# A change to a kernel

A Trainium2 kernel in raw Bass. Each change is traced through the code before it is run; then its result is given, and at the end why.

## The inputs

From the reference program:

~~~python
D_MODEL = 1024
BATCH = 1
SEQ = 1024
DEPTH = 1
CTX_LEN = 256
GRID_W = 64
N_MOD = 9
EPS = 1e-6
D_FF = 2816
ATTN_HEADS = 8
ATTN_KV_HEADS = 2
HEAD_DIM = 64
ROPE_AXIS_DIM = HEAD_DIM // 2
ROPE_THETA = 10000.0
BLOCK_Q = 128
GLA_HEADS = 4
GLA_DK = 64
GLA_DV = 128
GLA_RANK = 16
GLA_GATE_NORM = 16.0
GLA_CHUNK = 64
ATTN_Q_W = ATTN_HEADS * HEAD_DIM
ATTN_KV_W = ATTN_KV_HEADS * HEAD_DIM
GLA_K_W = GLA_HEADS * GLA_DK
GLA_V_W = GLA_HEADS * GLA_DV
N_BRANCH = 2
IN_SIZES = (ATTN_Q_W, ATTN_KV_W, ATTN_KV_W, GLA_K_W, GLA_K_W, GLA_V_W, GLA_V_W, 2 * GLA_RANK, N_BRANCH * D_MODEL)
IN_SPLITS = tuple(int(v) for v in np.cumsum(IN_SIZES)[:-1])
IN_WIDTH = int(sum(IN_SIZES))
kernel_name = "hybrid_gqa_gla_macaron_dit_layer"
_drawn_inputs = setup_inputs
def setup_inputs(seed: int = 0) -> dict:
    key = jax.random.key(seed)
    ks = jax.random.split(key, 19)
    def nrm(k, shape, scale):
        return jax.random.normal(k, shape, jnp.float32) * scale
    D = D_MODEL
    return {
        "x": nrm(ks[0], (BATCH, SEQ, D), 1.0),
        "c": nrm(ks[1], (BATCH, D), 1.0),
        "ctx": nrm(ks[2], (BATCH, CTX_LEN, D), 1.0),
        "c_ctx": nrm(ks[3], (D,), 1.0),
        "w_mod": nrm(ks[4], (DEPTH, D, N_MOD * D), 0.5 * D ** -0.5),
        "b_mod": nrm(ks[5], (DEPTH, N_MOD * D), 0.02),
        "g_norm": 1.0 + nrm(ks[6], (DEPTH, 3, D), 0.02),
        "w_ffn_up": nrm(ks[7], (DEPTH, 2, D, 2 * D_FF), D ** -0.5),
        "w_ffn_down": nrm(ks[8], (DEPTH, 2, D_FF, D), D_FF ** -0.5),
        "w_in": nrm(ks[9], (DEPTH, D, IN_WIDTH), D ** -0.5),
        "g_q": 1.0 + nrm(ks[10], (DEPTH, HEAD_DIM), 0.02),
        "g_k": 1.0 + nrm(ks[11], (DEPTH, HEAD_DIM), 0.02),
        "w_decay": nrm(ks[12], (DEPTH, 2, GLA_RANK, GLA_K_W), GLA_RANK ** -0.5),
        "b_decay": nrm(ks[13], (DEPTH, 2, GLA_K_W), 0.1),
        "g_gla": 1.0 + nrm(ks[14], (DEPTH, GLA_DV), 0.02),
        "w_branch": nrm(ks[15], (DEPTH, N_BRANCH, ATTN_Q_W, D), ATTN_Q_W ** -0.5),
        "b_gate": nrm(ks[16], (DEPTH, N_BRANCH * D), 0.1),
        "w_out": nrm(ks[17], (DEPTH, D, D), D ** -0.5),
        "g_final": 1.0 + nrm(ks[18], (D,), 0.02),
    }
def setup_inputs(seed=0):
    import zlib
    import numpy as np
    out = dict(_drawn_inputs(seed))
    spreads = {}
    factors = {'ctx': 5.422,
     'c_ctx': 4.585,
     'b_mod': 3.422,
     'g_norm': 8.0,
     'g_q': 8.0,
     'g_k': 8.0,
     'w_decay': 2.808,
     'b_decay': 8.0,
     'g_gla': 8.0,
     'b_gate': 8.0,
     'g_final': 2.904}
    for name, (base, spread) in spreads.items():
        noise = np.random.default_rng([zlib.crc32(name.encode()), seed]).standard_normal(out[name].shape)
        drawn = base * np.exp(spread * noise) if base else spread * noise
        out[name] = __import__('jax').numpy.asarray(drawn.astype(out[name].dtype))
    for name, factor in factors.items():
        out[name] = (out[name] * factor).astype(out[name].dtype)
    return out
~~~

## The kernel

This version passes the check below. Parts that the changes do not touch are left out, as marked.

~~~python
from contextlib import ExitStack
import concourse.bass as bass
from concourse import mybir
import numpy as np
F32 = mybir.dt.float32
F32R = mybir.dt.float32r
I32 = mybir.dt.int32
ALU = mybir.AluOpType
ACT = mybir.ActivationFunctionType
AX_X = mybir.AxisListType.X
P = 128
D = 1024
KT = D // P
SEQ = 1024
CTX = 256
TOK = SEQ + CTX
# ... lines 17 to 19 left out
GLA_HEADS, DK, DV = 4, 64, 128
# ... lines 21 to 26 left out
ALL = LAT + [(1024, 256)]
# ... lines 28 to 35 left out
PANEL0 = 2
CHUNK = 128
N_CHUNKS = TOK // CHUNK
LAT_CHUNKS = SEQ // CHUNK
def shape_constants():
    c = np.zeros((P, N_CONST, P), np.float32)
    i = np.arange(P)
    c[i, K_ID, i] = 1
    c[:, K_ONES] = 1
    c[:, K_BLK] = (i[:, None] // HD == i[None, :] // HD)
    c[i, K_PERM, i ^ (HD // 2)] = 1
    for n in range(N_LEVELS):
        half = CHUNK >> (n + 1)
        same = i[:, None] // (2 * half) == i[None, :] // (2 * half)
        other = (i[:, None] // half) != (i[None, :] // half)
        c[:, K_MASK + n] = same & other
    return c.reshape(P, N_CONST * P)
def rope_tables():
    axis = HD // 2
    freqs = np.float32(ROPE_THETA) ** (-np.arange(0, axis, 2, dtype=np.float32) / np.float32(axis))
    t = np.arange(SEQ)
    row, col = (t // GRID_W).astype(np.float32), (t % GRID_W).astype(np.float32)
    ang = np.concatenate([row[:, None] * freqs, col[:, None] * freqs], axis=-1).astype(np.float32)
    d = np.arange(P)
    sign = np.where(d % HD < HD // 2, -1, 1).astype(np.float32)
    cos, sin = np.cos(ang).T, np.sin(ang).T
    return np.stack([cos[d % axis], sin[d % axis] * sign[:, None]]).astype(np.float32)
def build(nc, x, c, ctx_in, c_ctx, w_mod, b_mod, g_norm, w_ffn_up, w_ffn_down, w_in, g_q, g_k,
          w_decay, b_decay, g_gla, w_branch, b_gate, w_out, g_final, consts, rope, out):
    stack = ExitStack()
    base = 16512
    def at(name, kb, shape, dt=F32):
        return nc.alloc_sbuf_tensor_at(name, [P, *shape], dt, offset=base + int(kb * 1024))
    def sem(name):
        return stack.enter_context(nc.semaphore(name))
    h0 = at("h0", 0, [KT, TOK])
# ... lines 72 to 77 stand in the diff
    wh, wl = at("wh", 148, [2, 1024], F32R), at("wl", 156, [2, 1024], F32R)
    silu_a = at("silu_a", 164, [3, 512])
    prod = at("prod", 170, [2, 512])
    sq = at("sq", 174, [2, 512])
    rstd = at("rstd", 178, [TOK])
    cols_a, cols_b = at("cols_a", 183, [P]), at("cols_b", 183.5, [16])
    modv = at("modv", 184, [72, 2])
    coef = at("coef", 184.75, [3, KT, 2])
    gates = at("gates", 185, [3, KT, 2])
    silu_c = at("silu_c", 185.25, [KT, 2])
    cst = at("cst", 185.5, [N_CONST, P])
    vec_a, vec_b = at("vec_a", 193, [P]), at("vec_b", 193.5, [P])
    norm_t = at("norm_t", 193, [2, 512])
    y_rows = at("y_rows", 104, [2, D])
    h1 = at("h1", 40, [KT, SEQ])
    n1h, n1l = at("n1h", 0, [KT, SEQ], F32R), at("n1l", 72, [KT, SEQ], F32R)
    hidh1, hidl1 = at("hidh1", 120, [2, SEQ], F32R), at("hidl1", 128, [2, SEQ], F32R)
    y_fin = at("y_fin", 0, [KT, SEQ])
    eps = cols_b[:, B_ROWS:B_ROWS + 1]
    ident = cst[:, K_ID, :]
    ones = cst[:, K_ONES, :]
    psum = stack.enter_context(nc.psum_tensor("psum", [P, 8 * 512], F32))
    ps = [psum[:, 512 * i:512 * (i + 1)] for i in range(8)]
    raw_loaded = [sem("raw_loaded0"), sem("raw_loaded1")]
    panel_split = sem("panel_split")
    panel_used = sem("panel_used")
    vec_loaded = sem("vec_loaded")
    const_loaded = sem("const_loaded")
    rows_loaded = [sem(f"rows_loaded{i}") for i in range(TOK // P)]
    cols_ready = sem("cols_ready")
    cols_copied = sem("cols_copied")
    turned = sem("turned")
    turn_evac_v, turn_evac_s = sem("turn_evac_v"), sem("turn_evac_s")
    silu_c_done = sem("silu_c_done")
    mod_loaded = [sem(f"mod_loaded{i}") for i in range(3)]
    mod_product = sem("mod_product")
    mod_copied, mod_turned = sem("mod_copied"), sem("mod_turned")
    mod_evac = sem("mod_evac")
    coef_done = sem("coef_done")
    out_stored = [sem("out_stored0"), sem("out_stored1")]
    fin_turned, fin_evac_v, fin_evac_s = sem("fin_turned"), sem("fin_evac_v"), sem("fin_evac_s")
    def split_panel(dve, p, n=1024):
        q, par = p
        dve.wait_ge(raw_loaded[par], 16 * q)
        dve.wait_ge(panel_used, 2 * q + par - 1)
        nc.vector.tensor_copy(wh[:, par, 0:n], raw[:, par, 0:n]).then_inc(panel_split, 1)
        dve.wait_ge(panel_split, 4 * q + 2 * par + 1)
        nc.vector.tensor_tensor(wl[:, par, 0:n], raw[:, par, 0:n], wh[:, par, 0:n].bitcast(F32),
                                ALU.subtract).then_inc(panel_split, 1)
    def pn(p):
        return (p // 2, p % 2)
    def load_panel(sp, p, dst, src):
        q, par = p
        sp.wait_ge(panel_split, 4 * q + 2 * par - 2)
        sp.dma_start(dst, src).then_inc(raw_loaded[par], 16)
    def wait_panel(pe, p):
        q, par = p
        pe.wait_ge(panel_split, 4 * q + 2 * par + 2)
    def three(pe, o, hi_w, lo_w, hi_x, lo_x, first, last):
        pe.matmul(o, hi_w, hi_x, start=first, stop=False)
        pe.matmul(o, hi_w, lo_x, start=False, stop=False)
# ... lines 139 to 144 stand in the diff
            (vec_a[A_BMOD:A_BMOD + 72, :], rows(b_mod[0])),
            (vec_a[A_GNORM:A_GNORM + 24, :], g_norm[0].rearrange("i (r c) -> (i r) c", c=P)),
            (vec_a[A_GFINAL:A_GFINAL + 8, :], rows(g_final)),
            (vec_a[A_BGATE:A_BGATE + 16, :], rows(b_gate[0])),
            (vec_a[A_C:A_C + 8, :], rows(c[0])),
            (vec_b[B_CCTX:B_CCTX + 8, :], rows(c_ctx)),
            (vec_b[B_BDEC:B_BDEC + 4, :], b_decay[0].rearrange("i (r c) -> (i r) c", c=P)),
            (vec_b[B_GGLA:B_GGLA + 1, :], g_gla),
            (vec_b[B_GQ:B_GQ + 1, 0:HD], g_q), (vec_b[B_GQ:B_GQ + 1, HD:P], g_q),
            (vec_b[B_GK:B_GK + 1, 0:HD], g_k), (vec_b[B_GK:B_GK + 1, HD:P], g_k),
        ]
        sp.dma_start(cst[:, :, :], consts.rearrange("p (n c) -> p n c", c=P)).then_inc(const_loaded, 16)
        for dst, src in vec:
            sp.dma_start(dst, src).then_inc(vec_loaded, 16)
# ... lines 159 to 171 stand in the diff
        pe.wait_ge(vec_loaded, 16 * N_VEC_DMA)
        pe.transpose(ps[7][:, 0:P], vec_a[:, :], ident).then_inc(cols_ready, 1)
        pe.transpose(ps[7][:, P:P + B_ROWS], vec_b[0:B_ROWS, :], ident[0:B_ROWS, 0:B_ROWS]).then_inc(cols_ready, 1)
        for i in range(TOK // P):
            pe.wait_ge(rows_loaded[i], 16)
            for q in range(2):
                u = 2 * i + q
                if u >= 6:
                    pe.wait_ge(turn_evac_s if q else turn_evac_v, (u - 6) // 2 + 1)
                for k in range(4):
                    mm = pe.transpose(ps[u % 6][:, k * P:(k + 1) * P],
                                      x_rows[:, i, (4 * q + k) * P:(4 * q + k + 1) * P], ident)
                mm.then_inc(turned, 1)
        pe.wait_ge(silu_c_done, 2)
        pe.wait_ge(cols_copied, 3)
        pe.wait_ge(turn_evac_v, 10)
        pe.wait_ge(turn_evac_s, 10)
    def mod_pe(pe, blocks, to_turn):
        def turn(n):
            pe.wait_ge(mod_copied, n + 1)
            for q in range(4):
                m = 4 * (n % MOD_GROUP) + q
                mm = pe.transpose(ps[3 + n // MOD_GROUP][:, 2 * m:2 * m + 2],
                                  mod_row[0:2, n % 2, q * P:(q + 1) * P], ident[0:2, 0:2])
            mm.then_inc(mod_turned, 1)
        for n in blocks:
            if n >= 2:
                pe.wait_ge(mod_copied, n - 1)
            for half in range(2):
# ... lines 201 to 207 stand in the diff
                turn(n - 2)
        for n in blocks[-2:]:
            if n in to_turn:
                turn(n)
    def mod_copy(dve, n):
        dve.wait_ge(mod_product, 2 * (n + 1))
        if n >= 2:
            dve.wait_ge(mod_turned, n - 1)
        nc.vector.tensor_copy(mod_row[0:2, n % 2, :], ps[6 + n % 2][0:2, :]).then_inc(mod_copied, 1)
    def mod_finish(dve, i):
        dve.wait_ge(mod_turned, MOD_GROUP * (i + 1))
        nc.vector.tensor_tensor(modv[:, 24 * i:24 * i + 24, :],
                                ps[3 + i][:, 0:48].rearrange("p (n s) -> p n s", s=2),
                                cols_a[:, A_BMOD + 24 * i:A_BMOD + 24 * i + 24].unsqueeze(2)
                                .to_broadcast([P, 24, 2]), ALU.add).then_inc(mod_evac, 1)
        dve.wait_ge(mod_evac, i + 1)
        nc.vector.scalar_tensor_tensor(
            coef[:, i, :, :], modv[:, 8 * (3 * i + 1):8 * (3 * i + 2), :], 1.0,
            cols_a[:, A_GNORM + 8 * i:A_GNORM + 8 * i + 8].unsqueeze(2).to_broadcast([P, 8, 2]),
            ALU.add, ALU.mult).then_inc(coef_done, 1)
        nc.vector.tensor_scalar(gates[:, i, :, :], modv[:, 8 * (3 * i + 2):8 * (3 * i + 3), :],
                                1.0 if i == 1 else 0.5, None, ALU.mult).then_inc(coef_done, 1)
    def turn_evac(nc_copy, q, done):
        for i in range(TOK // P):
            u = 2 * i + q
            nc_copy(u, h0[:, 4 * q:4 * q + 4, i * P:(i + 1) * P],
                    ps[u % 6][:, :].rearrange("p (k t) -> p k t", k=4)).then_inc(done, 1)
    def load_act(act):
        act.wait_ge(cols_copied, 3)
        nc.scalar.activation(silu_c[:, :, 0], cols_a[:, A_C:A_C + 8], ACT.Silu).then_inc(silu_c_done, 1)
        nc.scalar.activation(silu_c[:, :, 1], cols_b[:, B_CCTX:B_CCTX + 8], ACT.Silu).then_inc(silu_c_done, 1)
        def copy(u, o, i):
            act.wait_ge(turned, u + 1)
            return nc.scalar.activation(o, i, ACT.Copy)
# ... lines 242 to 286 left out
        def pe(self, pe, before=lambda c: None):
            for c, (t0, w) in enumerate(self.chunks):
                before(c)
                for k in range(KT):
                    u = c * KT + k
                    pe.wait_ge(self.sq_done, self.u0 + u + 1)
                    pe.matmul(ps[c][:, 0:w], ones, sq[:, u % 2, 0:w], start=(k == 0), stop=(k == KT - 1))\
                        .then_inc(self.sq_used, 1)
        def dve(self, dve, after=lambda u: None):
# ... lines 296 to 328 left out
    class Ffn:
# ... lines 330 to 362 left out
        def pe(self, pe):
            C = len(self.chunks)
            def body(g, last):
                for j in range(4):
                    t, half = j // 2, j % 2
                    wait_panel(pe, self.panel(g, j))
                    for c, (t0, w) in enumerate(self.chunks):
                        if j == 0:
                            self.norm.normed(pe, c)
                        pe.wait_ge(self.b_free if half else self.a_free, g * (2 * C) + (t * C + c + 1))
                        if j == 1 and c == 2:
                            pe.wait_ge(self.down_free, g * (8 * C) + self.n_down)
                        o = ps[c + 3 * half][:, 0:w]
                        for k in range(KT):
                            mm = three(pe, o, wh[:, self.slot(j), k * P:(k + 1) * P],
                                       wl[:, self.slot(j), k * P:(k + 1) * P],
                                       self.norm.hi[:, k, t0:t0 + w], self.norm.lo[:, k, t0:t0 + w],
                                       k == 0, k == KT - 1)
                        mm.then_inc(self.up_done if c < C - 1 else panel_used, 1)
                for j in range(4, 6):
                    wait_panel(pe, self.panel(g, j))
                    for n in range(4):
                        for c, (t0, w) in enumerate(self.chunks):
                            i = ((j - 4) * 4 + n) * C + c
                            if j == 4 and n == 0:
                                pe.wait_ge(self.hid_done, g * (4 * C) + 2 * (C + c) + 2)
                            pe.wait_ge(self.down_free, g * (8 * C) + (i + 1))
                            o = ps[self.down_banks[i % self.n_down]][:, 0:w]
                            for k in range(2):
                                cols = slice(k * 512 + n * P, k * 512 + (n + 1) * P)
                                mm = three(pe, o, wh[:, self.slot(j), cols], wl[:, self.slot(j), cols],
                                           self.hh[:, k, t0:t0 + w], self.hl[:, k, t0:t0 + w], k == 0, k == 1)
                            mm.then_inc(self.down_done if not (n == 3 and c == C - 1) else panel_used, 1)
            self.run(pe, body)
        def wait_up(self, eng, g, t, half, c):
            C = len(self.chunks)
            if c < C - 1:
                eng.wait_ge(self.up_done, g * (4 * (C - 1)) + ((2 * t + half) * (C - 1) + c + 1))
            else:
                eng.wait_ge(panel_used, g * 6 + (self.panel0 + 2 * t + half + 1))
# ... lines 403 to 412 left out
        def dve(self, dve):
# ... lines 414 to 442 left out
            def body(g, last):
                for j in range(6):
                    if j < 4:
                        split_panel(dve, self.panel(g, j + 1))
# ... lines 447 to 450 left out
                    if j >= 4:
                        residual(g, j, (0,))
                        if not (last and j == 5):
                            split_panel(dve, self.panel(g, j + 1))
# ... lines 455 to 458 left out
    def result_pe(pe, ready):
        for i in range(SEQ // P):
            ready(pe, i)
            for q in range(2):
# ... lines 463 to 465 left out
                for k in range(4):
                    mm = pe.transpose(ps[2 + u % 6][:, k * P:(k + 1) * P],
                                      y_fin[:, 4 * q + k, i * P:(i + 1) * P], ident)
                mm.then_inc(fin_turned, 1)
# ... lines 470 to 491 left out
    vtok = at("vtok", 80, [N_CHUNKS, GLA_HEADS * DV])
# ... lines 493 to 495 left out
    last = at("last", 152, [4, N_CHUNKS])
    elast = at("elast", 152.5, [4, N_CHUNKS])
# ... lines 498 to 542 left out
    saved = [sem(f"saved{i}") for i in range(4)]
    h_saved = sem("h_saved")
    def win_sp(sp, panel0, ffn0, norm):
        w = w_in[0].rearrange("(k p) n -> p k n", p=P)
        for i, (col, width, _, _) in enumerate(win):
            p = panel0 + i
            load_panel(sp, pn(p), raw[:, p % 2, 0:KT * width].rearrange("p (k n) -> p k n", k=KT),
# ... lines 550 to 553 left out
    def win_pe(pe, panel0, norm):
        u = 0
        for i, (_, m, chunks, _) in enumerate(win):
            p = panel0 + i
            wait_panel(pe, pn(p))
            for c, (t0, w) in enumerate(chunks):
# ... lines 560 to 563 left out
                for k in range(KT):
                    cols = slice(k * m, (k + 1) * m)
                    mm = three(pe, ps[u % 8][0:m, 0:w], wh[:, p % 2, cols], wl[:, p % 2, cols],
                               norm.hi[:, k, t0:t0 + w], norm.lo[:, k, t0:t0 + w], k == 0, k == KT - 1)
                mm.then_inc(win_done if c < len(chunks) - 1 else panel_used, 1)
                u += 1
    def win_act(act, panel0):
        act.wait_ge(h_saved, 16)
        inner, kept = 0, sum(len(ch) for _, _, ch, _ in win[:N_KEPT])
        for u, (i, c) in enumerate(win_units):
            _, m, chunks, target = win[i]
            t0, w = chunks[c]
            if c < len(chunks) - 1:
                inner += 1
                act.wait_ge(win_done, inner)
            else:
                act.wait_ge(panel_used, panel0 + i + 1)
            src = ps[u % 8][0:m, 0:w]
            if i < N_KEPT:
                nc.scalar.activation(target(t0, w), src, ACT.Copy).then_inc(win_evac, 1)
                continue
            n = u - kept
            if n >= 4:
                act.wait_ge(saved[n % 4], 16 * (n // 4))
            if target < 4:
                nc.scalar.activation(staged[:, n % 4, :], src, ACT.Silu).then_inc(win_evac, 1)
            else:
                b = A_BGATE + target - 4
                nc.scalar.activation(staged[:, n % 4, :], src, ACT.Sigmoid, bias=cols_a[:, b:b + 1])\
                    .then_inc(win_evac, 1)
            act.wait_ge(win_evac, u + 1)
            act.dma_start(gate_dram[target, :, t0:t0 + w], staged[:, n % 4, :]).then_inc(saved[n % 4], 16)
    def win_dve(dve, panel0):
        for i, (_, width, _, _) in enumerate(win):
            if i >= 1:
                split_panel(dve, pn(panel0 + i), KT * width)
    dec_loaded = sem("dec_loaded")
    dec_zero = sem("dec_zero")
    g_abs, g_exp, g_ln = sem("g_abs"), sem("g_exp"), sem("g_ln")
    g_logit, g_min, g_la = sem("g_logit"), sem("g_min"), sem("g_la")
    g_scan = sem("g_scan")
    g_last, g_elast, g_diff, g_dexp, g_kk = sem("g_last"), sem("g_elast"), sem("g_diff"), sem("g_dexp"), sem("g_kk")
    g_vt, g_vcopy = sem("g_vt"), sem("g_vcopy")
# ... lines 607 to 615 stand in the diff
        b = [9, 8, 7, 6, 5, 4, 3, 2, 1][s]
        fs = [8, 0, 1, 2, 3, 4, 5, 6, 7]
        bs = [8, 7, 6, 5, 4, 3, 2, 1, 0]
        steps.append((0, f, None if s == 0 else fs[s - 1], fs[s]))
        steps.append((1, b, None if s == 0 else bs[s - 1], bs[s]))
    def gla_state_pe(pe, n_win_units):
        pe.wait_ge(win_evac, n_win_units)
        for ch in range(N_CHUNKS):
            if ch >= 2:
                pe.wait_ge(g_vcopy, ch - 1)
            for j in range(4):
                mm = pe.transpose(ps[4 + ch % 2][:, j * P:(j + 1) * P], gv_f[:, j, ch * P:(ch + 1) * P], ident)
            mm.then_inc(g_vt, 1)
        pe.wait_ge(dec_loaded, 32)
        for u, (j, c) in enumerate(dec_units):
            t0, w = ALL[c]
            if u >= 2:
                pe.wait_ge(g_min, u - 1)
            pe.matmul(ps[u % 2][:, 0:w], wdec[0:2 * RANK, j * P:(j + 1) * P], low_f[0:2 * RANK, t0:t0 + w],
                      start=True, stop=True).then_inc(g_logit, 1)
        def turn_keys(s):
            d, ch, _, _ = steps[s]
            if s >= 2:
                pe.wait_ge(g_kcopy, s - 1)
# ... lines 640 to 648 stand in the diff
            pe.wait_ge(g_kcopy, s + 1)
            if s >= 2:
                pe.wait_ge(g_state, s - 1)
            for hd in (0, 2, 1, 3):
                r = DK * (hd % 2)
                mm = pe.matmul(ps[2 + 2 * (s % 2) + hd % 2][r:r + DK, (hd // 2) * P:(hd // 2 + 1) * P],
                               ktok[:, s % 2, hd * DK:(hd + 1) * DK], vtok[:, ch, hd * DV:(hd + 1) * DV],
                               start=(hd < 2), stop=True, skip_group_check=True)
            mm.then_inc(g_ds, 1)
    def gla_state_act(act):
        for ch in range(N_CHUNKS):
            act.wait_ge(g_vt, ch + 1)
            nc.scalar.activation(vtok[:, ch, :], ps[4 + ch % 2][:, :], ACT.Copy).then_inc(g_vcopy, 1)
        for u, (j, c) in enumerate(dec_units):
            t0, w = ALL[c]
            b = cols_b[:, B_BDEC + j:B_BDEC + j + 1]
            act.wait_ge(g_logit, u + 1)
            nc.scalar.activation(la[:, j, t0:t0 + w], ps[u % 2][:, 0:w], ACT.Abs, bias=b).then_inc(g_abs, 1)
        for j in range(4):
            act.wait_ge(g_abs, 3 * (j + 1))
            nc.scalar.activation(la[:, j, :], la[:, j, :], ACT.Exp, scale=-1.0).then_inc(g_exp, 1)
        for j in range(4):
            act.wait_ge(g_exp, j + 1)
            nc.scalar.activation(la[:, j, :], la[:, j, :], ACT.Ln, bias=1.0).then_inc(g_ln, 1)
        act.wait_ge(g_last, 4)
        nc.scalar.activation(elast[:, :, :], last[:, :, :], ACT.Exp, scale=1.0 / GATE_NORM).then_inc(g_elast, 1)
        for j in range(4):
            act.wait_ge(g_diff, j + 1)
            nc.scalar.activation(dexp[:, j % 2, :], dexp[:, j % 2, :], ACT.Exp, scale=-1.0 / GATE_NORM)\
                .then_inc(g_dexp, 1)
        for s in range(len(steps)):
            act.wait_ge(g_kt, s + 1)
            if s >= 2:
                act.wait_ge(g_ds, s - 1)
            nc.scalar.activation(ktok[:, s % 2, :], ps[s % 2][:, 0:2 * P], ACT.Copy).then_inc(g_kcopy, 1)
    def gla_state_dve(dve):
        nc.vector.memset(wdec[0:2 * RANK, :], 0.0).then_inc(dec_zero, 1)
        for u, (j, c) in enumerate(dec_units):
            t0, w = ALL[c]
            b = cols_b[:, B_BDEC + j:B_BDEC + j + 1]
            dve.wait_ge(g_abs, u + 1)
            nc.vector.tensor_scalar(cum[:, j, t0:t0 + w], ps[u % 2][:, 0:w], b, 0.0, ALU.add, ALU.min)\
                .then_inc(g_min, 1)
        dve.wait_ge(g_min, len(dec_units))
        for j in range(4):
            dve.wait_ge(g_ln, j + 1)
            nc.vector.tensor_tensor(la[:, j, :], cum[:, j, :], la[:, j, :], ALU.subtract).then_inc(g_la, 1)
            dve.wait_ge(g_la, j + 1)
            for ch in range(N_CHUNKS):
                s = slice(ch * P, (ch + 1) * P)
                if j < 2:
                    o, i = cum[:, j, s], la[:, j, s]
# ... lines 701 to 706 stand in the diff
            nc.vector.tensor_copy(last[:, j, :], v[:, :, P - 1] if j < 2 else v[:, :, 0]).then_inc(g_last, 1)
        dve.wait_ge(g_last, 4)
        def decayed_keys(j):
            dve.wait_ge(g_dexp, j + 1)
            nc.vector.tensor_tensor(kk[:, j, :], dexp[:, j % 2, :], gk_f[:, j % 2, :], ALU.mult).then_inc(g_kk, 1)
        for j in range(4):
            v = cum[:, j, :].rearrange("p (n t) -> p n t", t=P)
            if j >= 2:
                dve.wait_ge(g_kk, j - 1)
            nc.vector.tensor_tensor(dexp[:, j % 2, :].rearrange("p (n t) -> p n t", t=P), v,
                                    last[:, j, :].unsqueeze(2).to_broadcast([P, N_CHUNKS, P]),
                                    ALU.subtract).then_inc(g_diff, 1)
# ... lines 719 to 724 stand in the diff
            if s >= 2:
                dve.wait_ge(g_half, 2 * (s - 1))
            for t in range(2):
                for par in range(2):
                    r = slice(DK * par, DK * par + DK)
                    ds = ps[2 + 2 * (s % 2) + par][r, t * P:(t + 1) * P]
                    done = g_state if (t, par) == (1, 1) else g_half
                    if src is None:
                        nc.vector.tensor_copy(states[r, d, dst, t, :], ds).then_inc(done, 1)
                    else:
                        nc.vector.scalar_tensor_tensor(states[r, d, dst, t, :], states[r, d, src, t, :],
                                                       elast[r, 2 * d + t, ch:ch + 1], ds, ALU.mult, ALU.add)\
                            .then_inc(done, 1)
    g_half = sem("g_half")
    g_lq, g_eq, g_qk, g_sc, g_pred, g_oz, g_oc = (sem("g_lq"), sem("g_eq"), sem("g_qk"), sem("g_sc"), sem("g_pred"),
                                                  sem("g_oz"), sem("g_oc"))
    g_qd, g_qde = sem("g_qd"), sem("g_qde")
    N_SCORES = N_LEVELS + 1
    def bank_of(par, cc):
        return 2 * (cc // 2) + par
    def gla_intra_pe(pe):
        for hf in range(2):
            for lv in range(N_SCORES):
                g = hf * N_SCORES + lv
                pe.wait_ge(g_qk, 2 * g + 2)
                if g >= 2:
                    pe.wait_ge(g_pred, 4 * (g - 1))
                if lv == 1 and hf > 0:
                    pe.wait_ge(g_oc, 4 * hf)
                if g == 0:
                    pe.wait_ge(g_state, len(steps))
                for cc in range(4):
                    for hd in range(GLA_HEADS):
                        r, t, par = slice(DK * (hd % 2), DK * (hd % 2) + DK), hd // 2, hd % 2
# ... lines 759 to 762 left out
                        mm = pe.matmul(ps[4 * (lv % 2) + bank_of(par, cc)][:, col:col + P], w, qcs[lv % 2][r, t, tok],
                                       start=True, stop=True)
                mm.then_inc(g_sc, 1)
# ... lines 766 to 769 left out
            for cc in range(4):
                ch = 4 * hf + cc
                for hd in range(GLA_HEADS):
# ... lines 773 to 776 left out
                    for d in range(2):
                        mm = pe.matmul(o, states[r, d, ch, t, :], qdec[r, d, t, cc * P:(cc + 1) * P],
                                       start=False, stop=(d == 1))
            mm.then_inc(g_oz, 1)
# ... lines 781 to 794 left out
    def gla_intra_dve(dve):
        dve.wait_ge(g_state, len(steps))
        def outputs(hf):
            dve.wait_ge(g_oz, hf + 1)
            for cp in range(2):
                for par in range(2):
                    src = ps[4 + 2 * cp + par][:, :].rearrange("p (c t i) -> p t c i", c=2, t=2)
                    dst = gla_o[:, par::2, hf * 512 + cp * 256:hf * 512 + cp * 256 + 256]\
                        .rearrange("p t (c i) -> p t c i", c=2)
                    nc.vector.tensor_copy(dst, src).then_inc(g_oc, 1)
        for n in range(4):
            dve.wait_ge(saved[n], 16 * 10)
        for hf in range(2):
# ... lines 808 to 840 left out
            def take(lv):
                g = hf * N_SCORES + lv
                dve.wait_ge(g_sc, g + 1)
                for b in range(4):
                    par, cp = b % 2, b // 2
                    dst = scores[:, par, 2 * cp:2 * cp + 2, :, :].rearrange("p c t i -> p (c t) i")
                    src = ps[4 * (lv % 2) + b][:, :].rearrange("p (n i) -> p n i", i=P)
                    if lv == 0:
                        if hf > 0:
                            dve.wait_ge(g_oz, hf)
                        nc.vector.tensor_copy(dst, src).then_inc(g_pred, 1)
                    else:
                        dve.wait_ge(g_pred, 4 * g + b - 3)
                        m = cst[:, K_MASK + lv - 1:K_MASK + lv, :].bitcast(I32).to_broadcast([P, 4, P])
                        nc.vector.copy_predicated(dst, m, src).then_inc(g_pred, 1)
# ... lines 856 to 873 left out
    def gla_out_sp(sp):
        for n in range(4):
            sp.wait_ge(saved[n], 16 * 10)
        sp.wait_ge(g_oz, 2)
        sp.dma_start(gz_s[:, :, :], gate_dram[0:4].rearrange("n p t -> p n t")).then_inc(z_loaded, 16)
    def gla_out_act(act):
# ... lines 880 to 891 left out
        for half in range(2):
            act.wait_ge(o_ln, 4 * half + 4)
            r = gla_r[:, 4 * half:4 * half + 4, :]
# ... lines 895 to 932 left out
    def qk_act(act):
        def square(u):
            src, _, w = qk_src(qk_units[u])
            if u >= 2:
                act.wait_ge(k_ss, u - 1)
            nc.scalar.activation(qk_sq[:, u % 2, 0:w], src, ACT.Square).then_inc(k_sq, 1)
# ... lines 939 to 948 left out
        for u, (kind, t, c) in enumerate(qk_units):
            t0, w = ALL[c]
            act.wait_ge(k_rot, u + 1)
            for half in range(2):
                own = slice(HD * half, HD * half + HD)
                other = slice(HD * (1 - half), HD * (1 - half) + HD)
                r = rot[own, u % 2, 0:w]
                if kind == "q":
                    nc.scalar.activation(qs[own, 2 * t + half, t0:t0 + w], r, ACT.Copy).then_inc(k_hi, 1)
                else:
                    for o in (own, other):
                        nc.scalar.activation(kh[o, half, t0:t0 + w], r, ACT.Copy).then_inc(k_hi, 1)
    def qk_pe(pe):
        pe.wait_ge(o_ln, 8)
        for u, (n0, _, n) in enumerate(qk_blocks):
            pe.wait_ge(k_sq, u + 1)
            for b in range(n):
                mm = pe.matmul(ps[0][:, 2 * (n0 + b):2 * (n0 + b) + 2], qk_sq[:, u % 2, b * P:(b + 1) * P],
                               cst[:, K_BLK, ::HD], start=True, stop=True)
            mm.then_inc(k_ss, 1)
        for n in range(3):
            for b in range(4 if n < 2 else 2):
                kt = 4 * n + b
                mm = pe.transpose(ps[4 + n][:, b * P:(b + 1) * P], v_f[:, kt * P:(kt + 1) * P], ident)
            mm.then_inc(v_turned, 1)
        pe.wait_ge(v_lo, 3)
        def spread(u):
# ... lines 976 to 983 left out
            for b in range(n):
                w = (k_r if kind == "k" else q_r)[:, n0 + b, :]
                mm = pe.matmul(ps[u % 4][:, b * P:(b + 1) * P], w, ident, start=True, stop=True)
            mm.then_inc(k_r_done, 1)
# ... lines 988 to 1000 left out
    def qk_dve(dve):
# ... lines 1002 to 1004 left out
        for n in range(3):
            m = 4 if n < 2 else 2
            src = ps[4 + n][:, 0:m * P].rearrange("p (b g d) -> p b g d", b=m, g=2)
            dve.wait_ge(v_turned, n + 1)
            nc.vector.tensor_copy(vv[:, 4 * n:4 * n + m, :, 0, :], src).then_inc(v_hi, 1)
            dve.wait_ge(v_hi, n + 1)
            nc.vector.tensor_tensor(vv[:, 4 * n:4 * n + m, :, 1, :], src,
                                    vv[:, 4 * n:4 * n + m, :, 0, :].bitcast(F32), ALU.subtract).then_inc(v_lo, 1)
        def low(u):
# ... lines 1014 to 1016 left out
            for half in range(2):
                own = slice(HD * half, HD * half + HD)
                other = slice(HD * (1 - half), HD * (1 - half) + HD)
                r = rot[own, u % 2, 0:w]
                if kind == "q":
                    hd = 2 * t + half
                    nc.vector.tensor_tensor(qs[other, hd, t0:t0 + w], r, qs[own, hd, t0:t0 + w].bitcast(F32),
                                            ALU.subtract).then_inc(k_lo, 1)
                else:
                    for o in (own, other):
                        nc.vector.tensor_tensor(kl[o, half, t0:t0 + w], r, kh[own, half, t0:t0 + w].bitcast(F32),
# ... lines 1028 to 1030 left out
        for u, unit in enumerate(qk_units):
            kind, t, c = unit
            src, t0, w = qk_src(unit)
# ... lines 1034 to 1036 left out
            if c == 2:
                nc.vector.scalar_tensor_tensor(rot[:, u % 2, 0:w], src, g, r, ALU.mult, ALU.mult).then_inc(k_rot, 1)
                low(u - 1)
                continue
            nc.vector.scalar_tensor_tensor(qn[:, m % 2, 0:w], src, g, r, ALU.mult, ALU.mult).then_inc(k_norm, 1)
# ... lines 1042 to 1065 left out
    K_TILES = TOK // P
# ... lines 1067 to 1072 left out
    def att_pe(pe):
        pe.wait_ge(k_lo, N_K_LO)
        pe.wait_ge(v_lo, 3)
        def score(i, context):
# ... lines 1077 to 1082 left out
            for t0, w in ALL[2:] if context else LAT:
# ... lines 1084 to 1086 left out
                mm = pe.matmul(o, q, kl[:, kv, t0:t0 + w], start=False, stop=True)
            mm.then_inc(s_ctx if context else s_lat, 1)
        def turn(i, groups):
            pe.wait_ge(exp_lat, i + 1)
            pe.wait_ge(dg_done, i + 1)
            for r in groups:
# ... lines 1093 to 1096 left out
                for kt in range(a, b):
                    mm = pe.matmul(turned_of(i, r)[:, (kt - a) * P:(kt - a + 1) * P],
                                   probs[i % 3][:, kt * P:(kt + 1) * P], diag[:, i % 2, :], start=True, stop=True)
                mm.then_inc(t_done, 1)
        def values(v, tiles):
# ... lines 1102 to 1106 left out
            for kt in tiles:
                w = vv[:, kt, kv, :, :].rearrange("p a d -> p (a d)")
                pe.matmul(o, w, pth[:, v % 2, kt, :], start=(kt == 0), stop=False)
                mm = pe.matmul(o, w, ptl[:, v % 2, kt, :], start=False, stop=(kt == K_TILES - 1))
            if K_TILES - 1 in tiles:
                mm.then_inc(pv_done, 1)
# ... lines 1113 to 1227 left out
    def merge_sp(sp, panel0):
        wb = w_branch[0].rearrange("b (k p) n -> p (b k) n", p=P)
        sp.wait_ge(a_lo, N_PAIR)
        for n in range(KT):
            load_panel(sp, pn(panel0 + n), raw[:, (panel0 + n) % 2, :].rearrange("p (k n) -> p k n", k=KT),
# ... lines 1233 to 1239 left out
        for n in range(KT):
            load_panel(sp, pn(panel0 + KT + n), raw[:, (panel0 + KT + n) % 2, :].rearrange("p (k n) -> p k n", k=KT),
# ... lines 1242 to 1246 left out
    def merge_pe(pe, panel0):
        pe.wait_ge(a_lo, N_PAIR)
        for n in range(KT):
            p = panel0 + n
            wait_panel(pe, pn(p))
            for b, (hi, lo) in enumerate(((ah, al), (glah, glal))):
                for c, (t0, w) in enumerate(LAT):
# ... lines 1254 to 1256 left out
                    for k in range(4):
                        cols = slice((4 * b + k) * P, (4 * b + k + 1) * P)
                        mm = three(pe, ps[u % 8][:, :], wh[:, p % 2, cols], wl[:, p % 2, cols],
                                   hi[:, k, t0:t0 + w], lo[:, k, t0:t0 + w], k == 0, k == 3)
                    mm.then_inc(m_done if (b, c) != (1, 1) else panel_used, 1)
        pe.wait_ge(m_lo, 16)
        for n in range(KT):
            p = panel0 + KT + n
            wait_panel(pe, pn(p))
            for c, (t0, w) in enumerate(LAT):
# ... lines 1267 to 1269 left out
                for k in range(KT):
                    cols = slice(k * P, (k + 1) * P)
                    mm = three(pe, ps[u % 8][:, :], wh[:, p % 2, cols], wl[:, p % 2, cols],
                               mh[:, k, t0:t0 + w], ml[:, k, t0:t0 + w], k == 0, k == KT - 1)
                mm.then_inc(w_done if c == 0 else panel_used, 1)
    def merge_dve(dve, panel0):
        split_panel(dve, pn(panel0))
        for n in range(KT):
            p = panel0 + n
            split_panel(dve, pn(p + 1))
# ... lines 1280 to 1299 left out
        for n in range(KT):
            p = panel0 + KT + n
            if n + 1 < KT:
                split_panel(dve, pn(p + 1))
# ... lines 1304 to 1313 left out
    norm0 = Norm(0, 0, h0, nh0, nl0, ALL)
    ffn0 = Ffn("f0", 0, 0, h0, norm0, hidh0, hidl0, ALL, PANEL0)
    norm1 = Norm(3, 1, h0, nh0, nl0, ALL)
    win_p0 = ffn0.end_panel
    merge_p0 = win_p0 + len(win)
    norm2 = Norm(6, 2, h1, n1h, n1l, LAT)
    ffn1_p0 = merge_p0 + 2 * KT
# ... lines 1321 to 1323 left out
        return lambda eng, c, k: f(eng) if (c, k) == (0, 0) else None
    block = stack.enter_context(nc.Block())
    @block.sync
    def _(sp):
        load_sp(sp)
        ffn0.sp(sp)
        win_sp(sp, win_p0, ffn0, norm1)
        gla_setup_sp(sp)
        gla_out_sp(sp)
        qk_sp(sp)
        merge_sp(sp, merge_p0)
        ffn1.sp(sp)
        result_sp(sp)
    @block.scalar
    def _(act):
        load_act(act)
        def ready0(act):
            act.wait_ge(turn_evac_v, 10)
            act.wait_ge(turn_evac_s, 10)
            act.wait_ge(coef_done, 2)
        norm0.act(act, once(ready0))
        ffn0.act(act)
        norm1.act(act, once(ffn0.wait_end))
        win_act(act, win_p0)
        gla_state_act(act)
        gla_intra_act(act)
        gla_out_act(act)
        qk_act(act)
        att_act(act)
        norm2.act(act, once(lambda a: a.wait_ge(w_res, 16)))
        ffn1.act(act)
        norm3.act(act, once(ffn1.wait_end))
        result_copy(act, 1, lambda o, i: nc.scalar.activation(o, i, ACT.Copy), fin_evac_s)
    @block.tensor
    def _(pe):
# ... lines 1359 to 1367 stand in the diff
        gla_state_pe(pe, len(win_units))
        gla_intra_pe(pe)
        gla_out_pe(pe)
        qk_pe(pe)
        att_pe(pe)
        merge_pe(pe, merge_p0)
        norm2.pe(pe)
        ffn1.pe(pe)
        norm3.pe(pe)
        result_pe(pe, lambda pe, i: pe.wait_ge(norm3.scaled, norm3.u0 + KT * (1 + i // 4)) if i % 4 == 0 else None)
    @block.vector
    def _(dve):
        dve.sem_inc(panel_split, 2 * PANEL0)
        load_dve(dve)
        dve.wait_ge(turn_evac_s, 10)
# ... lines 1383 to 1396 stand in the diff
        norm1.dve(dve)
        win_dve(dve, win_p0)
        dve.wait_ge(win_evac, len(win_units))
        gla_state_dve(dve)
        gla_intra_dve(dve)
        gla_out_dve(dve)
        qk_dve(dve)
        att_dve(dve)
        merge_dve(dve, merge_p0)
        dve.wait_ge(w_res, 16)
        split_panel(dve, pn(ffn1_p0))
        norm2.dve(dve)
        ffn1.dve(dve)
        ffn1.wait_end(dve)
        norm3.dve(dve)
        result_copy(dve, 0, lambda o, i: nc.vector.tensor_copy(o, i), fin_evac_v)
    stack.close()
_INS = ["x", "c", "ctx", "c_ctx", "w_mod", "b_mod", "g_norm", "w_ffn_up", "w_ffn_down", "w_in", "g_q", "g_k",
        "w_decay", "b_decay", "g_gla", "w_branch", "b_gate", "w_out", "g_final"]
_OUTS = [((1, SEQ, D), "float32")]
def kernel(**inputs):
    import numpy as _np
    import concourse.bacc as _bacc
    from concourse import mybir as _mybir
    from concourse.bass_utils import run_bass_kernel_spmd as _run
    nc = _bacc.Bacc("TRN2", target_bir_lowering=False, num_devices=1)
    arrays, args = {}, []
    given = {name: _np.ascontiguousarray(inputs[name]) for name in _INS}
    given["shape_consts"] = shape_constants()
    given["rope_tables"] = rope_tables()
    for name, a in given.items():
        arrays[f"in_{name}_dram"] = a
        args.append(nc.dram_tensor(f"in_{name}_dram", a.shape, _mybir.dt.from_np(a.dtype), kind="ExternalInput").ap())
    for i, (shape, dtype) in enumerate(_OUTS):
# ... lines 1431 to 1436 left out
~~~

## The check

Each version is built for the chip and then run in the instruction-level simulator with its race detector on. The run must end, and the outputs must be finite and agree with the reference within bounds. A version can fail by a data race, a semaphore race, a deadlock, NaN or inf, wrong values, a read of memory that it has not written, or a refusal by the build. The simulator fills memory that was never written with NaN and refuses most reads of bytes that still belong to an earlier tile.

## Change 1, to the kernel above

~~~diff
--- before.py
+++ after.py
@@ -72,6 +72,8 @@
     nh0, nl0 = at("nh0", 40, [KT, TOK], F32R), at("nl0", 80, [KT, TOK], F32R)
     x_rows = at("x_rows", 40, [TOK // P, D])
     mod_raw = [at("mod_raw0", 120, [4, 512]), at("mod_raw1", 128, [4, 512]), at("mod_raw2", 164, [4, 512])]
+    mod_raw_late = [at("mod_raw_late0", 140, [4, 512]), at("mod_raw_late1", 172, [4, 512]),
+                    at("mod_raw_late2", 164, [4, 512])]
     mod_row = at("mod_row", 201, [2, 512])
     hidh0, hidl0 = at("hidh0", 120, [2, TOK], F32R), at("hidl0", 130, [2, TOK], F32R)
     raw = at("raw", 140, [2, 1024])
@@ -139,6 +141,15 @@
         return pe.matmul(o, lo_w, hi_x, start=False, stop=last)
     MOD_BLOCKS = 9 * D // 512
     MOD_GROUP = MOD_BLOCKS // 3
+    MOD_LATE = 4 * MOD_GROUP
+    def mod_slot(p):
+        return (mod_raw if p < MOD_LATE else mod_raw_late)[p % 3]
+    def mod_load(sp, p):
+        n, half = p // 2, p % 2
+        if p >= 3:
+            sp.wait_ge(mod_product, p - 2)
+        src = w_mod[0].rearrange("(k p) n -> p k n", p=P)[:, 4 * half:4 * half + 4, n * 512:(n + 1) * 512]
+        sp.dma_start(mod_slot(p)[:, :, :], src).then_inc(mod_loaded[p % 3], 16)
     def load_sp(sp):
         rows = lambda a: a.rearrange("(r c) -> r c", c=P)
         vec = [
@@ -159,13 +170,8 @@
         for i in range(TOK // P):
             src = x[0, i * P:(i + 1) * P, :] if i < SEQ // P else ctx_in[0, i * P - SEQ:(i + 1) * P - SEQ, :]
             sp.dma_start(x_rows[:, i, :], src).then_inc(rows_loaded[i], 16)
-        mod_v = w_mod[0].rearrange("(k p) n -> p k n", p=P)
-        for p in range(2 * MOD_BLOCKS):
-            n, half = p // 2, p % 2
-            if p >= 3:
-                sp.wait_ge(mod_product, p - 2)
-            sp.dma_start(mod_raw[p % 3][:, :, :], mod_v[:, 4 * half:4 * half + 4, n * 512:(n + 1) * 512])\
-                .then_inc(mod_loaded[p % 3], 16)
+        for p in range(MOD_LATE):
+            mod_load(sp, p)
     N_VEC_DMA = 12
     def load_pe(pe):
         pe.wait_ge(const_loaded, 16)
@@ -201,7 +207,7 @@
                 p = 2 * n + half
                 pe.wait_ge(mod_loaded[p % 3], 16 * (p // 3 + 1))
                 for k in range(4):
-                    mm = pe.matmul(ps[6 + n % 2][0:2, :], silu_c[:, 4 * half + k, :], mod_raw[p % 3][:, k, :],
+                    mm = pe.matmul(ps[6 + n % 2][0:2, :], silu_c[:, 4 * half + k, :], mod_slot(p)[:, k, :],
                                    start=(p % 2 == 0 and k == 0), stop=(p % 2 == 1 and k == 3))
                 mm.then_inc(mod_product, 1)
             if n - 2 in to_turn:
@@ -607,9 +613,16 @@
     g_kt, g_kcopy, g_ds, g_state = sem("g_kt"), sem("g_kcopy"), sem("g_ds"), sem("g_state")
     dec_units = [(j, c) for j in range(4) for c in range(3)]
     def gla_setup_sp(sp):
+        sp.wait_ge(panel_split, 2 * merge_p0)
+        mod_load(sp, MOD_LATE)
+        mod_load(sp, MOD_LATE + 1)
         sp.wait_ge(dec_zero, 1)
         sp.dma_start(wdec[0:RANK, 0:256], w_decay[0, 0]).then_inc(dec_loaded, 16)
         sp.dma_start(wdec[RANK:2 * RANK, 256:512], w_decay[0, 1]).then_inc(dec_loaded, 16)
+        for n in range(4):
+            sp.wait_ge(saved[n], 16 * 10)
+        for p in range(MOD_LATE + 2, 2 * MOD_BLOCKS):
+            mod_load(sp, p)
     steps = []
     for s in range(9):
         f = [8, 9, 0, 1, 2, 3, 4, 5, 6][s]
@@ -640,9 +653,11 @@
             for t in range(2):
                 mm = pe.transpose(ps[s % 2][:, t * P:(t + 1) * P], kk[:, 2 * d + t, ch * P:(ch + 1) * P], ident)
             mm.then_inc(g_kt, 1)
+        pe.wait_ge(g_vcopy, N_CHUNKS)
+        mod_pe(pe, range(2 * MOD_GROUP, MOD_BLOCKS), range(2 * MOD_GROUP, MOD_BLOCKS))
         pe.wait_ge(g_kk, 4)
-        pe.wait_ge(g_vcopy, N_CHUNKS)
         turn_keys(0)
+        pe.wait_ge(mod_evac, 3)
         for s, (_, ch, _, _) in enumerate(steps):
             if s + 1 < len(steps):
                 turn_keys(s + 1)
@@ -701,6 +716,7 @@
                 else:
                     o, i = cum[:, j, s][:, ::-1], la[:, j, s][:, ::-1]
                 nc.vector.tensor_tensor_scan(o, ones, i, 0.0, ALU.mult, ALU.add).then_inc(g_scan, 1)
+            mod_copy(dve, 2 * MOD_GROUP + j)
         dve.wait_ge(g_scan, 4 * N_CHUNKS)
         for j in range(4):
             v = cum[:, j, :].rearrange("p (n t) -> p n t", t=P)
@@ -719,6 +735,9 @@
             if j >= 1:
                 decayed_keys(j - 1)
         decayed_keys(3)
+        for n in range(2 * MOD_GROUP + 4, MOD_BLOCKS):
+            mod_copy(dve, n)
+        mod_finish(dve, 2)
         dve.wait_ge(g_elast, 1)
         for s, (d, ch, src, dst) in enumerate(steps):
             dve.wait_ge(g_ds, s + 1)
@@ -1359,9 +1378,8 @@
         pe.sem_inc(panel_used, PANEL0)
         load_pe(pe)
         mod_pe(pe, range(0, MOD_GROUP), range(0, MOD_GROUP))
-        first = range(MOD_GROUP, MOD_GROUP + 4)
-        norm0.pe(pe, lambda c: mod_pe(pe, first, first[:-2]) if c == 2 else None)
-        mod_pe(pe, range(MOD_GROUP + 4, MOD_BLOCKS), range(MOD_GROUP + 2, MOD_BLOCKS))
+        norm0.pe(pe, lambda c: mod_pe(pe, range(MOD_GROUP, MOD_GROUP + 2), ()) if c == 2 else None)
+        mod_pe(pe, range(MOD_GROUP + 2, 2 * MOD_GROUP), range(MOD_GROUP, 2 * MOD_GROUP))
         ffn0.pe(pe)
         norm1.pe(pe)
         win_pe(pe, win_p0, norm1)
@@ -1383,14 +1401,10 @@
         for n in range(MOD_GROUP):
             mod_copy(dve, n)
         mod_finish(dve, 0)
-        due = {3: 6, 5: 7, 8: 8, 9: 9, 11: 10, 14: 11, 17: 12, 20: 13}
+        due = {3: 6, 5: 7, 11: 8, 14: 9, 18: 10, 22: 11}
         norm0.dve(dve, lambda u: mod_copy(dve, due[u]) if u in due else None)
-        for n in range(MOD_GROUP + len(due), MOD_BLOCKS):
-            if n == MOD_BLOCKS - 2:
-                split_panel(dve, pn(PANEL0))
-            mod_copy(dve, n)
+        split_panel(dve, pn(PANEL0))
         mod_finish(dve, 1)
-        mod_finish(dve, 2)
         ffn0.dve(dve)
         ffn0.wait_end(dve)
         split_panel(dve, pn(win_p0))
~~~

### Trace

1. Hunks in order.
   - `mod_raw_late`: three 8 KiB views at kb 140, 172 and 164.
   - `MOD_LATE = 4 * MOD_GROUP`, `mod_slot`, `mod_load`: semaphores `mod_product` and `mod_loaded`.
   - `load_sp`: loads only p < 24.
   - `mod_pe`: matmuls read `mod_slot(p)`.
   - `gla_setup_sp`: waits on `panel_split`, loads p = 24 and 25, then wdec, waits on `saved`, then loads p = 26..35.
   - `gla_state_pe`: blocks 12..17 before the key turns, plus a `mod_evac` wait; the `g_vcopy` wait moves up.
   - `gla_state_dve`: `mod_copy` 12..15 after the scans, 16 and 17 after the keys, then `mod_finish(dve, 2)`.
   - Tensor and vector blocks: early modulation shrinks to blocks 6..11, `due` changes, and `split_panel` moves.

2. Constants. MOD_BLOCKS = 9*1024/512 = 18, MOD_GROUP = 6, MOD_LATE = 24. Block n has halves p = 2n and 2n+1, so p < 24 is exactly blocks 0..11. The late blocks 12..17 use p = 24..35. Slot and block boundaries agree.

3. Early PE order. With c == 2, `mod_pe(pe, range(6, 8), ())` runs blocks 6 and 7 and turns nothing. Then blocks 8..11 run with turns 6..11. At n = 8 the PE waits for `mod_copied` 7 and turns block 6. At n = 11 it turns 9, and the tail turns 10 and 11. `mod_turned` reaches 12, which is what `mod_finish(dve, 1)` needs.

4. Can the new `due` block the vector engine against the PE? The entries 3:6 and 5:7 are unchanged, and their products are still issued at c == 2. At u = 11 block 8 is wanted, and its product comes after all of `norm0.pe`. The earlier code wanted block 10 at u = 11, also issued after `norm0.pe`, so the vector engine's wait is no stronger there. The delayed points 18 and 22 wait on later PE work that depends only on `mod_copied`. `mod_copy(8)` needs `mod_turned` 7, met by turn(6), which follows block 8's product and waits only for `mod_copied` 7. The norm has 3*8 = 24 units (the PE loop gives u = c*KT+k), so u = 22 should occur; the vector loop itself is left out. All six early copies are covered.

5. Moved `split_panel(dve, pn(PANEL0))`. It reads raw (kb 140..148) and writes wh and wl, while the early slots are at 120..136 and 164..172, so there is no overlap. For panel 2 it waits for raw_loaded[0] = 16 and panel_used ≥ 1, and the PE's `sem_inc(panel_used, PANEL0)` gives 2. It still precedes `ffn0.dve`. Banks 4, 6 and 7 are read by vector instructions ahead of `ffn0.dve`. The initial grants of `b_free` and `down_free` are left out.

6. Late loads, SP side. `panel_split` starts at 4 and gains 2 per panel. The last win panel, merge_p0-1, takes it to exactly 2*merge_p0 on its subtract, so the wait is reachable and the last reader of raw is done. `split_panel` on that panel had waited `panel_used` ≥ merge_p0-2, so the PE was past `norm1.pe` and its reads of sq. `norm1.dve` precedes `win_dve` on the vector queue. That orders load 24 (raw) and load 25 (172..180, covering prod's second half, sq and the start of rstd) behind the norm's printed users.

7. Slot 2 at 164..172. It lies on silu_a and the start of prod, and possibly on `staged`, whose address is left out. Loads 26 onward wait for all four `saved` at 160. Each `saved[n]` gets 40/4 = 10 stores if there are 40 gate units, the same figure `gla_intra_dve` waits for. The scalar engine's stores need win products, `h_saved` and its own earlier copies and stores, none of them later SP work, so no cycle forms.

8. Which GLA buffers lie at 140..148, 172..180 and on mod_row (201..205) in this phase? vtok is 80..100, and last and elast sit at 152 and 152.5. The addresses of la, cum, dexp, kk, gk_f, gv_f, low_f, states, ktok and wdec are left out, so a clash can be neither shown nor excluded. states and ktok are written only after late modulation's PE reads, as step 11 shows.

9. Does SP hold up the decay loads? `mod_load` 24 and 25 wait `mod_product` 22 and 23, already 24. Then `dec_zero` comes from the vector memset after `win_evac`. dec_loaded reaches 32, and the PE runs its 12 decay units before any late block. Load 27 waits for 25 products, i.e. p = 24 consumed; load 35 waits for 33. The Trainium skill's DMA page warns against two DMAs in flight on one semaphore; here load p starts only after p-3 was consumed, so each `mod_loaded` carries one at a time. p = 24 waits for 16*9 and p = 35 for 16*12, both right.

10. Late handshake by hand.
   - Blocks 12 and 13 need `mod_copied` 11 and 12, both present.
   - Block 14 needs `mod_copied` 13. `mod_copy(12)` comes after j = 0's scans, which need g_ln = 1; the scalar engine gets there from g_logit alone.
   - `mod_copy(13)` needs `mod_turned` 12, present. `mod_copy(14)` needs 13: turn(12) follows block 14's product and waits only for copy 12.
   - `mod_copy(15)` needs 14: turn(13) follows block 15.
   - The vector engine then runs the differences and keys, whose g_dexp comes from the scalar engine without the PE.
   - Meanwhile the PE may finish block 17's products, since that needs `mod_copied` 16 from copy 15. turn(15) follows.
   - Copies 16 and 17 need `mod_turned` 15 and 16, supplied; turns 16 and 17 bring 18, and `mod_finish` passes.
   No circle appears.

11. PSUM in this phase. Products use banks 6 and 7, last used by win units, and `win_evac` was awaited. Turns use bank 5, shared with value transposes; `pe.wait_ge(g_vcopy, N_CHUNKS)` now stands before them. `turn_keys(0)` writes bank 0 after g_kk = 4, behind all vector reads of the decay units. Steps write banks 2..5, and odd steps hit bank 5. `pe.wait_ge(mod_evac, 3)` puts them after the read of bank 5. ktok writes need g_kt from turn_keys(0), after all mod turns; states writes need g_ds, later still.

12. Operands: the matmuls stay fp32 with 2 output rows, and the copy is PSUM to SBUF, fp32. silu_c (185.25), cols_a (183) and modv (184) lie outside the late slots: 172+8 = 180. Group 2's coef and gates are first needed by norm2 and ffn1, both later on every printed queue. Norm and Ffn bodies are partly left out; the one printed wait, `act.wait_ge(coef_done, 2)`, needs only group 0. The coefficient ops read modv after `mod_evac` 3.

13. Closures: `merge_p0` is assigned before the block bodies call `gla_setup_sp`, and `mod_evac`, `mod_load` and `mod_pe` are defined earlier. Later loads into raw at merge follow a_lo, far behind block 17's products.

14. Weighing. Counts, banks and slot reuse all close on printed lines. The riskiest access is the DMA into 140 and 172; `sp.wait_ge(panel_split, 2 * merge_p0)` closes it against panel and norm users. What remains is an unseen GLA buffer at those addresses, which could show as a data race or as a refused read. The forecast is a pass, with that reservation.

Verdict before the run: it passes the check (chance of passing: 75 in 100).

### Result

The version passed the check.

## Why change 1 passed

A near version failed with a data race:

~~~text
PsumBankConflict: PSUM bank conflict (core 0): PE WRITE(psum) and the earlier DVE READ(psum) both use PSUM bank 5, partitions 64-95, and nothing orders them: the earlier instruction is DVE instruction #873 and engine PE is only synchronized with DVE instructions through #872.
Prior Instruction I-11823 : DVE TensorTensor wait:S[mod_turned]>=18 out=[dt.float32@modv_71_set+96:[[144, 128], [1, 48]]] in=[dt.float32@psum_set+2560:[[4096, 128], [1, 48]], dt.float32@cols_a_69_set+48:[[128, 128], [1, 24], [0, 2]]] op=AluOpType.add  update:S[mod_evac]++1
[cut]
~~~

From that version to this one:

~~~diff
--- before.py
+++ after.py
@@ -658,4 +658,5 @@
         pe.wait_ge(g_kk, 4)
         turn_keys(0)
+        pe.wait_ge(mod_evac, 3)
         for s, (_, ch, _, _) in enumerate(steps):
             if s + 1 < len(steps):
~~~

The change moves the last modulation turns, which write PSUM bank 5, to just before the GLA steps: `ps[3 + n // MOD_GROUP]` for blocks 12 to 17. `mod_finish(dve, 2)` reads that bank as `ps[3 + i][:, 0:48]`. The step matmuls then write banks 2 to 5 through `ps[2 + 2 * (s % 2) + hd % 2]`; odd steps with odd `hd` reach bank 5, rows 64 to 127.

In the near version nothing holds the PE back until that read is done. After the last modulation turn, which waits for `mod_copied` 18, the printed waits before step 1's matmuls are on `g_kk` and `g_kcopy`; `g_state` is awaited only from s = 2. `mod_copied` and `g_kk` reach those counts before `mod_finish`, and `g_kcopy` comes from the scalar engine. The message names this pair: a PE write and the DVE TensorTensor that waits `S[mod_turned]>=18` and reads psum+2560, which is 5*512, on partitions 64-95. The PE was synchronized only through DVE #872, one instruction before the read, #873.

The passing version adds `pe.wait_ge(mod_evac, 3)`. `mod_evac` is incremented by that very read, so its third increment means that bank 5 has been read. The rule is the PSUM page's: two engines on one bank and quadrant must be ordered, since the hardware does not arbitrate. The value transposes that used bank 5 earlier are closed off by `pe.wait_ge(g_vcopy, N_CHUNKS)`.

The trace in hindsight. The forecast was right. Step 11 decided it: it found odd steps hitting bank 5 and named the `mod_evac` wait as what puts them after the read. Recounted, p = 24..35, `mod_turned` 18 and `panel_split` 2*merge_p0 agree with the code. Step 11 says "Steps write banks 2..5, and odd steps hit bank 5", which holds: banks 4 and 5 for s odd. Step 14 called the DMA into 140 and 172 the riskiest access; the near run failed at bank 5 instead, a matter of ranking. Steps 4, 5, 8, 12 and 13 rested partly on left-out lines (initial grants, GLA buffer addresses, norm and Ffn bodies, the `a_lo` producer), and step 7 on an assumed 40 gate units. Two dependence claims are too narrow, without harm to the verdict: the PE work of step 4 waits on `mod_loaded` as well as `mod_copied`, and the scalar engine of step 10 passes its `g_vt` waits before those on `g_logit`. The pass settles, for the simulator, step 8's doubt of a buffer clash.

When late work borrows a PSUM bank that the following matmuls reuse, check that TensorE is synchronized with the reading engine through the last read of that bank, for instance by a wait on a semaphore which that read increments, not one incremented earlier on the reading engine.
